# A change to a kernel

A Trainium2 kernel in raw Bass for eight cores. Each change is traced through the code before it is run; then its result is given, and at the end why.

## The inputs

From the reference program:

~~~python
D_MODEL = 2048
BATCH = 4
SEQ = 2048
DEPTH = 1
DEC_BATCH = 128
DEC_SEQ = 8
PAST_LEN = 8192
D_CONV = D_MODEL // 2
CONV_WIDTH = 3
HEAD_DIM = 64
N_HEADS = (D_MODEL // 2) // HEAD_DIM
N_KV_HEADS = N_HEADS // 4
GROUP = N_HEADS // N_KV_HEADS
D_ATTN = N_HEADS * HEAD_DIM
D_KV = N_KV_HEADS * HEAD_DIM
WINDOW = 128
NUM_BUCKETS = 32
MAX_DISTANCE = 128
D_FF = -(-8 * D_MODEL // (3 * 256)) * 256
EPS = 1e-6
SPLIT_SIZES = (D_CONV, D_CONV, D_CONV, D_ATTN, D_KV, D_KV, D_MODEL, D_MODEL)
D_IN_PROJ = 3 * D_CONV + D_ATTN + 2 * D_KV + 2 * D_MODEL
def setup_inputs(seed: int = 0) -> dict:
    key = jax.random.key(seed)
    ks = jax.random.split(key, 20)
    f32 = jnp.float32
    wc = min(WINDOW, PAST_LEN)
    def nrm(k, shape, scale):
        return jax.random.normal(k, shape, f32) * scale
    return {
        'x_prompt': nrm(ks[0], (BATCH, SEQ, D_MODEL), 1.0),
        'x_sample': nrm(ks[1], (DEC_BATCH, DEC_SEQ, D_MODEL), 1.0),
        'cache_k': nrm(ks[2], (DEPTH, DEC_BATCH, wc, N_KV_HEADS, HEAD_DIM), 1.0),
        'cache_v': nrm(ks[3], (DEPTH, DEC_BATCH, wc, N_KV_HEADS, HEAD_DIM), 1.0),
        'state_conv': nrm(ks[4], (DEPTH, DEC_BATCH, CONV_WIDTH - 1, D_CONV), 1.0),
        'rel_bias': nrm(ks[5], (NUM_BUCKETS, N_HEADS), 0.5),
        'w_in': nrm(ks[6], (DEPTH, D_MODEL, D_IN_PROJ), D_MODEL ** -0.5),
        'w_conv': nrm(ks[7], (DEPTH, CONV_WIDTH, D_CONV), CONV_WIDTH ** -0.5),
        'w_conv_out': nrm(ks[8], (DEPTH, D_CONV, D_MODEL), D_CONV ** -0.5),
        'sinks': nrm(ks[9], (DEPTH, N_HEADS), 0.5),
        'w_attn_out': nrm(ks[10], (DEPTH, D_ATTN, D_MODEL), D_ATTN ** -0.5),
        'w_o': nrm(ks[11], (DEPTH, D_MODEL, D_MODEL), D_MODEL ** -0.5),
        'g_mix': 1.0 + nrm(ks[12], (DEPTH, D_MODEL), 0.02),
        'g_ffn': 1.0 + nrm(ks[13], (DEPTH, D_MODEL), 0.02),
        'w_gate': nrm(ks[14], (DEPTH, D_MODEL, D_FF), D_MODEL ** -0.5),
        'w_up': nrm(ks[15], (DEPTH, D_MODEL, D_FF), D_MODEL ** -0.5),
        'w_down': nrm(ks[16], (DEPTH, D_FF, D_MODEL), D_FF ** -0.5),
        'g_final': 1.0 + nrm(ks[17], (D_MODEL,), 0.02),
    }
~~~

## The kernel

This version passes the check below. Parts that the changes do not touch are left out, as marked.

~~~python
import math
from contextlib import ExitStack
import numpy as np
import concourse.bass as bass
import concourse.mybir as mybir
from concourse.bass_utils import run_bass_kernel_spmd
F32 = mybir.dt.float32
BF16 = mybir.dt.bfloat16
AF = mybir.ActivationFunctionType
ALU = mybir.AluOpType
AX = mybir.AxisListType
D = 2048
DFF = 5632
DIN = 8704
NCORES = 8
TP = 1024
TS = 128
TR = TP + TS
EXT = TR + 128
# ... lines 20 to 22 left out
KC = D // 128
# ... lines 24 to 41 left out
def build():
# ... lines 43 to 47 left out
    x_ext = din("x_ext", [EXT, D])
# ... lines 49 to 63 left out
    sinks = din("sinks", [1, 16])
    ttab = din("ttab", [33, 383])
    trev = din("trev", [33, 383])
    hsel_d = din("hsel", [128, 16])
    ident_d = din("ident", [128, 128])
    hmask_d = din("hmask", [128, 1])
    y_out = dout("y", [TR, D])
# ... lines 71 to 78 left out
    with stack:
        arena = stack.enter_context(nc.sbuf_tensor("arena", [128, SB_BYTES // 2], BF16))
        psum = stack.enter_context(nc.psum_tensor("psum", [128, 8, 512], F32))
        def sem(name):
            return stack.enter_context(nc.semaphore(name))
        def at(off, shape, dt):
            n = 4 if dt == F32 else 2
            for s in shape:
                n *= s
            assert off % 64 == 0 and off + n <= SB_BYTES, (off, shape)
            ap = arena[:, off // 2:(off + n) // 2]
            if dt == F32:
                ap = ap.bitcast(F32)
            if len(shape) == 2:
                ap = ap.rearrange("p (a b) -> p a b", a=shape[0])
            elif len(shape) == 3:
                ap = ap.rearrange("p (a b c) -> p a b c", a=shape[0], b=shape[1])
            return ap
        def bank(b):
            return psum[:, b, :]
        def bank16(b):
            return psum[:, b, :].bitcast(BF16)
        def bcast_rows(ap2d, n):
            return bass.AP(ap2d.tensor, ap2d.offset, [[0, n]] + [list(x) for x in ap2d.ap[1:]])
        g_bc = at(0, [D], F32)
        ident_f = at(8192, [128], F32)
        ident_b = at(8704, [128], BF16)
        sink_bc = at(8960, [16], F32)
        hsel = at(9024, [16], F32)
        hmask = at(9088, [1], F32)
        wcv = at(9152, [3, 8], F32)
        stat = at(9280, [64], F32)
        sink_col = at(9536, [1], F32)
        tmp16 = at(9600, [16], F32)
        bias_s = at(9664, [136], F32)
        rel = at(10240, [16], F32)
        tt = at(10304, [383], F32)
        tr = at(11840, [383], F32)
        W0 = 13824
        wslots = [at(W0 + i * 8192, [4096], BF16) for i in range(NW)]
# ... lines 119 to 125 stand in the diff
        vz = at(KB(86), [10, 2, 2 * 128], BF16).rearrange("p t i (u c) -> p t i u c", u=2)
        bias_p = at(KB(96), [16, 256], F32)
        qbd = at(KB(112), [NSEQ, 2, 128], BF16)
        NX = 6
        xt = [at(KB(x), [D], F32) for x in (40, 48, 112, 120, 128, 136)]
        xn_b = [at(KB(58) + i * 4096, [D], BF16) for i in range(3)]
        tt_b = at(KB(56), [383], BF16)
        tr_b = at(KB(56) + 768, [383], BF16)
        rel_h = at(KB(56) + 1536, [16], BF16)
        rel_l = at(KB(56) + 1600, [16], BF16)
        rel_t = at(KB(56) + 1664, [16], F32)
        rel_j = at(KB(56) + 1792, [16], F32)
        g_row = at(KB(136), [D], F32)
        ones = at(KB(144), [128], F32)
        lt_h = at(KB(74), [8, 128], BF16)
        lt_l = at(KB(70), [8, 128], BF16)
        raw = [at(W0 + (2 + 2 * i) * 8192, [4096], F32) for i in range(2)]
        L2 = KB(120)
# ... lines 144 to 150 stand in the diff
        t1b = [at(L2 + 11072 + i * 2048, [512], F32) for i in range(2)]
        t2b = at(L2 + 15168, [512], F32)
        sct = at(KB(137), [1024], F32)
        cst_p = at(KB(137), [1024], F32)
        cst_s = at(KB(141), [1024], F32)
        kvo = [at(i * 2048, [512], F32) for i in range(2)]
        pn = at(4096, [NSEQ, 128], BF16)
        attnT = qT
        sbs = [at(KB(137) + i * 2048, [512], F32) for i in range(3)]
        pts = at(KB(143), [2, 2, 2 * 128], BF16).rearrange("p b u (k t) -> p b u k t", k=2)
        pbs = [at(10304 + i * 1024, [2, 256], BF16) for i in range(2)]
        pq = [at(12352 + i * 256, [128], BF16) for i in range(2)]
        hm_b = at(12864, [128], BF16)
        ptq = at(13120, [256], BF16)
        NVB = 10
# ... lines 166 to 170 left out
        mergedT = at(KB(76), [KC, TR], BF16)
# ... lines 172 to 174 left out
        hnT = at(KB(76), [KC, TR], BF16)
# ... lines 176 to 179 left out
        guT = [at(KB(121) - i * 9216, [4, TR], BF16) for i in range(2)]
# ... lines 181 to 185 left out
        K0, V0, Q0, CV0, GC0, GA0 = 0, 256, 512, 1536, 4608, 6656
        W_V, W_K, W_Q, W_CONV, W_MRG, W_O = 0, 1, 2, 6, 22, 46
        p_v, p_q, p_cb, p_mg, p_wo, p_gu, p_dn = (sem("p_" + n) for n in ("v", "q", "cb", "mg", "wo", "gu", "dn"))
        loads = [(0, p_v, 10)] * 2
        loads += [(1, p_q, (n + 1) * 6) for n in range(4)]
        loads += [(1, p_cb, (n // 2 + 1) * 3) for n in range(16)]
# ... lines 192 to 198 left out
        W_GU, W_DN = {}, {}
        for kind, j in PHASES:
            if kind == "gu":
                W_GU[j] = len(loads)
                loads += [(1, p_gu, (20 if n < 2 else 24) if j == 0 else (j * 2 + n // 2 + 1) * 12) for n in range(4)]
            else:
                W_DN[j] = len(loads)
                loads += [(1, p_dn, j * 36 + (n + 1) * 18) for n in range(2)]
        landed = []
        for n, (k, _, _) in enumerate(loads):
            landed.append(16 * k + (landed[n - NW] if n >= NW else 0))
        w_in_sem = [sem(f"w_landed{i}") for i in range(NW)]
        x_in = [sem(f"x_in{i}") for i in range(NX)]
        c_g, c_id, c_sk, c_hs, c_hm, c_tt, c_tr, c_rel = (sem("c_" + n) for n in ("g", "id", "sk", "hs", "hm", "tt", "tr", "rel"))
        c_wcv, c_sc = sem("c_wcv"), sem("c_sc")
# ... lines 214 to 220 stand in the diff
        v_cst = sem("v_cst")
        st_cst, st_kvo, st_win = sem("st_cst"), sem("st_kvo"), sem("st_win")
        p_l, v_t, v_m, a_e, v_r, v_n, p_t, a_p, p_o, a_o = (sem("at_" + n) for n in ("l", "t", "m", "e", "r", "n", "pt", "p", "po", "o"))
        ld_k, ld_v = sem("ld_k"), [sem(f"ld_v{i}") for i in range(NVB)]
        sp_b, sv_k, sv_t, sv_m, sv_p, sv_o, sa_e, sv_r, sv_n = (sem("sm_" + n) for n in ("b", "k", "t", "m", "p", "o", "e", "r", "n"))
        a_mg, v_mg = sem("a_mg"), sem("v_mg")
        h_in, v_wo = [sem(f"h_in{i}") for i in range(9)], sem("v_wo")
        c_g2, c_g3 = sem("c_g2"), sem("c_g3")
        m_sq, m_rs, m_xb, m_tp, m_ev0, m_ev1 = (sem("m_" + n) for n in ("sq", "rs", "xb", "tp", "ev0", "ev1"))
        ld_x = [sem("ld_x0"), sem("ld_x1")]
        m_sm = sem("m_sm")
        a_gu, v_gu, v_dn = sem("a_gu"), sem("v_gu"), sem("v_dn")
        v_nr, v_mr, v_fr = sem("v_nr"), sem("v_mr"), sem("v_fr")
        f_sq, f_rs, f_y, st_y = sem("f_sq"), sem("f_rs"), sem("f_y"), [sem(f"st_y{i}") for i in range(4)]
        v_ns = sem("v_ns")
# ... lines 236 to 244 left out
            place(turn_bank, m_ev0, r + 1)
            bank_read.append((m_ev1, r + 1))
        for g in range(36):
            place(wo_bank, v_wo, g + 1)
            if turn_after(g) is not None:
                place_turn(turn_after(g))
        for kind, j in PHASES[:-2]:
            for n in range(12 if kind == "gu" else 36):
                if kind == "gu":
                    place(gate_bank, a_gu, 12 * j + n + 1)
                    bank_read.append((v_gu, 12 * j + n + 1))
                    if j == 0 and n < 3:
                        place_turn(6 + n)
                else:
                    place(down_bank, v_dn, 36 * j + n + 1)
# ... lines 260 to 270 stand in the diff
                head_bank[kind, n] = 4 + len(head_read) % 4
                head_read.append({"b": [(b_cp, n + 1)], "v": [(v_v, n + 1)], "k": [(a_k, n + 1), (v_k, n + 1)]}[kind])
        main_read = [(a_q, 4 * m + d) for m in range(8) for d in (1, 2, 4)]
        for c in range(8):
            main_read.append((v_a, 3 * c + 1))
            for x in (1, 2):
                main_read += [(a_cc, 3 * c + x + 1), (v_u, 3 * c + x + 1), (v_a, 3 * c + x + 1)]
        def cv_bank(c, r):
            return bank((24 + 7 * c + r) % 3)
        NQS, NCS = 35, 104
        NSLOT = NQS + NCS
        NP, S0 = 64, 34
        def att_pair(s):
            return s // 8, s % 8, s // 32
        def q_cv(ap):
# ... lines 286 to 288 left out
        def v3(ap):
            return ap.rearrange("p (s t) -> p s t", t=8)
        block = stack.enter_context(nc.Block())
        @block.sync
        def _(e):
            def x_load(i):
                if i >= NX:
                    e.wait_ge(n_xb, i - NX + 1)
                e.dma_start(out=xt[i % NX], in_=x_ext[i * 128:(i + 1) * 128, :]).then_inc(x_in[i % NX], 16)
            def raw_load(i, c0):
                e.dma_start(out=raw[i].rearrange("p (k n) -> p k n", k=KC),
                            in_=w_in[:, c0:c0 + 256].rearrange("(k p) n -> p k n", p=128)).then_inc(ld_raw[i], 16)
            e.dma_start(out=g_row[0:1], in_=g_mix).then_inc(c_g, 16)
            e.dma_start(out=rel[0:33], in_=rel_ext).then_inc(c_rel, 16)
# ... lines 303 to 317 stand in the diff
                x_load(i)
            for j in range(3):
                e.dma_start(out=wcv[:, j, :], in_=w_conv[j:j + 1, :].rearrange("o (c p) -> p (o c)", p=128),
                            allow_slow_non_contiguous=True).then_inc(c_wcv, 16)
            e.wait_ge(n_xb, 6)
            e.dma_start(out=sct[0:32], in_=sc).then_inc(c_sc, 16)
            e.wait_ge(a_kvo, 1)
            e.dma_start(out=knp_out, in_=kvo[0][:, 0:256]).then_inc(st_kvo, 16)
            e.dma_start(out=vnp_out, in_=kvo[0][:, 256:512]).then_inc(st_kvo, 16)
            e.wait_ge(a_kvo, 2)
            for s in range(NSEQ):
                e.dma_start(out=ks_out[s, 120:128, :], in_=kvo[1][s * 8:(s + 1) * 8, 0:256]).then_inc(st_kvo, 16)
                e.dma_start(out=vs_out[s, 120:128, :], in_=kvo[1][s * 8:(s + 1) * 8, 256:512]).then_inc(st_kvo, 16)
            e.dma_start(out=ks_out[:, 0:120, :], in_=ck[:, 8:128, :]).then_inc(st_win, 16)
# ... lines 332 to 337 left out
            for i in range(9):
# ... lines 339 to 342 left out
                e.dma_start(out=g_bc, in_=bcast_rows(g_ffn, 128)).then_inc(c_g2, 16)
            e.wait_ge(m_xb, 9)
            e.dma_start(out=g_bc, in_=bcast_rows(g_fin, 128)).then_inc(c_g3, 16)
# ... lines 346 to 359 left out
        def _(e):
# ... lines 361 to 380 left out
            e.memset(ones[0:1], 1.0).then_inc(g_one, 1)
# ... lines 382 to 392 left out
            for qp in range(4):
                load(W_Q + qp, w_in, 0, KC, Q0 + qp * 256, 256)
# ... lines 395 to 426 left out
            for pair in range(8):
                n = W_MRG + 3 * pair
                load(n, w_in, 0, KC, GC0 + pair * 256, 256)
                load(n + 1, w_in, 0, KC, GA0 + pair * 256, 256)
                t, s = slot(n + 2)
                vy = t.rearrange("p (k n) -> p k n", k=KC)
# ... lines 433 to 443 left out
            for kind, j in PHASES:
                if kind == "gu":
                    for hp in range(2):
                        load(W_GU[j] + 2 * hp, w_g, 0, KC, j * 512 + hp * 256, 256)
                        load(W_GU[j] + 2 * hp + 1, w_u, 0, KC, j * 512 + hp * 256, 256)
# ... lines 449 to 452 left out
        def _(e):
# ... lines 454 to 457 left out
            def group(out, pairs):
                last = len(pairs) - 1
                for k, (l, r) in enumerate(pairs):
                    ins = e.matmul(out, lhsT=l, rhs=r, start=(k == 0), stop=(k == last))
                return ins
            head = 0
            def bias_chunk(bk, r):
                for sl in range(32):
                    s = r * 32 + sl
                    for j, rl_ in enumerate((rel_h, rel_l)):
                        ins = e.matmul(bk[:, sl * 16:(sl + 1) * 16], lhsT=tt_b[0:33, 255 - s:255 - s + 128],
                                       rhs=rl_[0:33, :], start=(j == 0), stop=(j == 1))
                ins.then_inc(b_mm, 1)
            def bias_sample(bk):
                e.wait_ge(v_setup, 23)
                for (c0, n, t0) in ((0, 128, 127), (128, 8, 255)):
                    for t_ in range(8):
                        for j, lt_ in enumerate((lt_h, lt_l)):
                            ins = e.matmul(bk[:, c0:c0 + n], lhsT=lt_[0:33, t_, :], rhs=tr_b[0:33, t0 - t_:t0 - t_ + n],
                                           start=(t_ == 0 and j == 0), stop=(t_ == 7 and j == 1))
                ins.then_inc(b_mm, 1)
            def head_work(kind, n):
                nonlocal head
                if head >= 4:
                    for read, count in head_read[head - 4]:
                        e.wait_ge(read, count)
                head += 1
                bk = bank(head_bank[kind, n])
                if kind == "b":
                    if n < 8:
                        bias_chunk(bk, n)
                    else:
                        bias_sample(bk)
                elif kind == "k":
# ... lines 492 to 498 stand in the diff
                else:
                    if n == 0:
                        e.wait_ge(g_cast, 1)
                        e.wait_ge(a_cast, 1)
                    e.wait_ge(n_ev0, n + 1)
                    e.wait_ge(n_ev1, n + 1)
                    if n >= 8:
                        group(bk[:, 0:256], [(xnT[:, k, n * 128:(n + 1) * 128], wk(W_K, KC)[:, k, :]) for k in range(KC)])
                    group(bk[:, 256:512], [(xnT[:, k, n * 128:(n + 1) * 128], wk(W_V, KC)[:, k, :]) for k in range(KC)]).then_inc(p_v, 1)
            e.wait_ge(c_g, 16)
            e.wait_ge(g_one, 1)
            for q in range(4):
                ins = e.matmul(bank(q), lhsT=ones[0:1], rhs=g_row[0:1, q * 512:(q + 1) * 512], start=True, stop=True)
            ins.then_inc(p_g, 1)
            e.wait_ge(v_setup, 5)
            for i in range(-1, 10):
# ... lines 515 to 521 stand in the diff
                        e.wait_ge(n_ev1, i - 1)
                    for c in range(KC):
                        o = bank16((i % 2) * 2 + c // 8)[:, (c % 8) * 128:(c % 8 + 1) * 128]
                        ins = e.transpose(out=o, in_=xn_b[i % 3][:, c * 128:(c + 1) * 128], identity=ident_b)
                    ins.then_inc(n_tp, 1)
                for kind, n in HEAD[i]:
                    head_work(kind, n)
            e.wait_ge(c_sc, 16)
            for c in range(8):
                ins = e.transpose(out=bank(3)[:, c * 32:(c + 1) * 32], in_=sct[0:32, c * 128:(c + 1) * 128],
                                  identity=ident_f[0:32, 0:32])
            ins.then_inc(p_st, 1)
            pos = 0
            def main_bank():
                nonlocal pos
# ... lines 537 to 546 left out
            def q_pairs(m, g):
                r0, n = G3[g]
                w3 = wk(W_Q + m // 2, KC)
                return [(w3[:, k, m % 2 * 128:(m % 2 + 1) * 128], xnT[:, k, 128 + r0:128 + r0 + n]) for k in range(KC)]
            def c_pairs(c, j, e0, n):
                w = [wslots[(W_CONV + 2 * c + kh) % NW][:, 0:8 * 384].rearrange("p (k n) -> p k n", k=8) for kh in range(2)]
                return [(w[k // 8][:, k % 8, j * 128:(j + 1) * 128], xnT[:, k, e0:e0 + n]) for k in range(KC)]
            def queries(m, i):
                if i == 0 and m % 2 == 0:
                    wait_load(W_Q + m // 2)
                if i in (0, 2, 4):
                    queries.bank = main_bank()
                if i == 4:
                    group(queries.bank[:, 0:128], q_pairs(m, 2)).then_inc(p_q, 1)
                else:
                    ins = half(queries.bank, q_pairs(m, i // 2), i % 2)
                    if i % 2 == 1:
                        ins.then_inc(p_q, 1)
            def conv(c, i):
                if i == 0:
# ... lines 567 to 577 stand in the diff
                    conv.bank = main_bank()
                ins = half(conv.bank, c_pairs(c, (1, 2, 0)[r], 128 + g * 512, 512), h)
                if h == 1:
                    ins.then_inc((p_cc, p_ch, p_cb)[r], 1)
            def logits(s):
                m, blk, i = att_pair(s)
                if blk == 0:
# ... lines 585 to 592 stand in the diff
                bk = bank(3 + s % 2).rearrange("p (u k) -> p u k", u=2)
                ins = e.matmul(bk[:, :, 1:256], lhsT=qT[:, m, blk * 128:(blk + 1) * 128], rhs=kz[:, i, :, blk * 128 + 1:blk * 128 + 256],
                               start=True, stop=(blk > 0))
                if blk == 0:
                    for u in range(2):
                        ins = e.matmul(bk[:, u, 1:128], lhsT=ident_b, rhs=hm_b[:, 0:127], start=False, stop=(u == 1))
                ins.then_inc(p_l, 1)
            def turn(s):
                e.wait_ge(v_n, 2 * s + 2)
                if s >= 2 and s % 2 == 0:
                    e.wait_ge(a_p, s // 2)
                elif s == 0:
                    e.wait_ge(a_kvo, 2)
                    e.wait_ge(v_v, 10)
                for u in range(2):
# ... lines 608 to 690 left out
            for pair in range(8):
                n = W_MRG + 3 * pair
                for ml in range(2):
                    for r0, w in G3:
# ... lines 695 to 697 left out
                        elif it == 0:
                            e.wait_ge(v_u, 24)
# ... lines 700 to 704 left out
                        group(bank(b0)[:, 0:w], [(wk(n, KC)[:, k, ms], xnT[:, k, 128 + r0:128 + r0 + w]) for k in range(KC)]).then_inc(p_mg, 1)
                        if it % 6 == 0:
                            wait_load(n + 1)
                        if it == 0:
                            e.wait_ge(v_a, 24)
                        group(bank(b0 + 1)[:, 0:w], [(wk(n + 1, KC)[:, k, ms], xnT[:, k, 128 + r0:128 + r0 + w]) for k in range(KC)]).then_inc(p_mg, 1)
                        if it % 6 == 0:
                            wait_load(n + 2)
                        group(bank(b0 + 2)[:, 0:w], [(wk(n + 2, KC)[:, k, ms], aT[:, k, r0:r0 + w]) for k in range(8)]).then_inc(p_mg, 1)
                        if it == 0:
                            e.wait_ge(v_cst, 2)
                        group(bank(b0 + 3)[:, 0:w], [(wk(n + 2, KC)[:, 8 + k, ms], attnT[:, k, r0:r0 + w]) for k in range(8)]).then_inc(p_mg, 1)
# ... lines 717 to 729 left out
            def turn_rows(r):
                e.wait_ge(m_xb, r + 1)
                for h in range(2):
                    bk = next_bank().bitcast(BF16)
                    for c in range(8):
                        ins = e.transpose(out=bk[:, c * 128:(c + 1) * 128], in_=hn_b[r % 2][:, (8 * h + c) * 128:(8 * h + c + 1) * 128], identity=ident_b)
# ... lines 736 to 739 left out
            for g, (i, nb) in enumerate(WO_ORDER):
# ... lines 741 to 750 left out
                group(next_bank(), [(mergedT[:, k, i * 128:(i + 1) * 128], wo(2 * nb + k // 8)[:, k % 8, :]) for k in range(KC)]).then_inc(p_wo, 1)
                if turn_after(g) is not None:
                    turn_rows(turn_after(g))
            def gate_up(j):
                for it in range(12):
# ... lines 756 to 762 left out
                    for u in range(2):
                        if mi % 2 == 0 and gi == 0:
                            wait_load(n + u)
                        group(next_bank()[:, 0:w], [(wk(n + u, KC)[:, k, ms], hnT[:, k, r0:r0 + w]) for k in range(KC)]).then_inc(p_gu, 1)
# ... lines 767 to 773 left out
            for kind, j in PHASES[:-2]:
                if kind == "gu":
                    gate_up(j)
                else:
                    e.wait_ge(v_gu, 12 * (j + 1))
                    for nb in range(4):
                        if nb % 2 == 0:
                            wait_load(W_DN[j] + nb // 2)
                        for i in range(9):
                            group(next_bank(), list(zip(rows(j, i), wd(j, nb)))).then_inc(p_dn, 1)
# ... lines 784 to 786 left out
            for i in range(9):
                if i % 4 == 0:
                    e.wait_ge(v_gu, 12 * NJ - 2 + i // 4)
                for nb in range(4):
                    group(next_bank(), list(zip(rows(NJ - 2, i) + rows(NJ - 1, i), wd(NJ - 2, nb) + wd(NJ - 1, nb)))).then_inc(p_dn, 1)
        @block.scalar
        def _(e):
            def square(i):
                e.wait_ge(x_in[i % NX], 16 * (i // NX + 1))
                if i >= 3:
                    e.wait_ge(n_tp, i - 2)
                e.activation(out=xn_b[i % 3], in_=xt[i % NX], func=AF.Square, accum_out=stat[:, i:i + 1]).then_inc(n_sq, 1)
                e.wait_ge(n_sq, i + 1)
                e.activation(out=stat[:, i:i + 1], in_=stat[:, i:i + 1], func=AF.Sqrt, scale=1.0 / D, bias=EPS).then_inc(n_rs, 1)
            def evict(i):
                e.wait_ge(n_tp, i + 1)
                e.activation(out=xnT[:, 0:8, i * 128:(i + 1) * 128], in_=bank16((i % 2) * 2).rearrange("p (c t) -> p c t", c=8),
# ... lines 804 to 810 stand in the diff
                    e.activation(out=kz[0:64, n % 2, 0, e0:e0 + ne], in_=bank(head_bank["k", n])[0:64, 0:ne], func=AF.Identity).then_inc(a_k, 1)
                elif kind == "v" and n >= 8:
                    e.wait_ge(n_xb, 10)
                    e.wait_ge(p_v, n + 1)
# ... lines 815 to 829 stand in the diff
                if i >= 1:
                    for kind, n in HEAD[i - 1]:
                        head_read_out(kind, n)
            for kind, n in HEAD[9]:
                head_read_out(kind, n)
            def queries(m, g):
                bk = bank((3 * m + g) % 3)
                e.wait_ge(p_q, 3 * m + g + 1)
                if g < 2:
                    e.activation(out=qT[:, m, g * 512:(g + 1) * 512], in_=bk, func=AF.Identity, scale=0.125).then_inc(a_q, 1)
                    return
                for u in range(2):
                    ps = slice(u * 64, (u + 1) * 64)
                    e.activation(out=qbd[ps, :, m // 4, m * 16 + u * 8:m * 16 + u * 8 + 8], in_=v3(bk[ps, 0:128]),
                                 func=AF.Identity, scale=0.125).then_inc(a_q, 1)
            def conv(c, i):
                x = {1: 0, 2: 0, 3: 1, 5: 1, 9: 2, 11: 2}.get(i)
                if x is None:
                    return
                n, off = 3 * c + x, (x - 1) * 512
                if i in (1, 3, 9):
                    if n >= 2:
# ... lines 852 to 858 stand in the diff
                else:
                    e.wait_ge(v_u, n + 1)
                    if n >= 2:
                        e.wait_ge(v_a, n - 1)
                    if x == 0:
                        e.activation(out=v3(t1b[n % 2][:, 0:128]), in_=us[:, :, 0:8], func=AF.Identity, scale=wcv[:, 0, c:c + 1]).then_inc(a_t1, 1)
                    else:
                        e.activation(out=t1b[n % 2], in_=ubuf[:, off:off + 512], func=AF.Identity, scale=wcv[:, 0, c:c + 1]).then_inc(a_t1, 1)
            def weights(s):
                st = 32 + s % 3 * 4
                for u in range(2):
                    sb = sbs[s % 3][:, u * 256:(u + 1) * 256]
                    if u == 0:
                        e.wait_ge(v_m, s + 1)
                    e.activation(out=sb, in_=sb, func=AF.Exp, bias=stat[:, st + u:st + u + 1],
                                 accum_out=stat[:, st + 2 + u:st + 3 + u]).then_inc(a_e, 1)
            def turned(q):
# ... lines 876 to 878 left out
                e.activation(out=pts.rearrange("p b u k t -> p (b u k t)"), in_=bank16(5), func=AF.Identity).then_inc(a_p, 1)
            def output(r):
                e.wait_ge(p_o, 2 * r + 2)
                m, b0 = r // 2, r % 2 * 512
                e.activation(out=attnT[:, m, b0:b0 + 512], in_=bank(6), func=AF.Identity).then_inc(a_o, 1)
# ... lines 884 to 928 left out
            def evict2(i):
                e.wait_ge(m_tp, i + 1)
                e.activation(out=hnT[:, 0:8, i * 128:(i + 1) * 128], in_=bank16(turn_bank[i]).rearrange("p (c t) -> p c t", c=8),
                             func=AF.Identity).then_inc(m_ev0, 1)
# ... lines 933 to 973 left out
        def _(e):
# ... lines 975 to 988 left out
            e.wait_ge(g_lt, 2)
            e.wait_ge(v_setup, 4)
            for lt_, rl_ in ((lt_h, rel_h), (lt_l, rel_l)):
                for t_ in range(8):
                    e.tensor_copy(out=lt_[0:33, t_, :].rearrange("p (h t) -> p h t", t=8)[:, :, t_], in_=rl_[0:33, :]).then_inc(v_setup, 1)
            def setup_rest():
                e.wait_ge(c_hs, 16)
                e.tensor_tensor(out=tmp16, in0=sink_bc, in1=hsel, op=ALU.mult).then_inc(v_setup, 1)
                e.wait_ge(v_setup, 24)
                e.tensor_reduce(out=sink_col, in_=tmp16, axis=AX.X, op=ALU.add).then_inc(v_setup, 1)
                e.wait_ge(c_hm, 16)
                e.tensor_scalar(out=hm_b, in0=ident_f, scalar1=0.0, scalar2=hmask[:, 0:1], op0=ALU.mult, op1=ALU.add).then_inc(v_setup, 1)
            def root(i):
                e.wait_ge(n_rs, i + 1)
# ... lines 1003 to 1009 stand in the diff
                e.scalar_tensor_tensor(out=xn_b[i % 3], in0=xt[i % NX], scalar=stat[:, i:i + 1], in1=g_bc, op0=ALU.mult, op1=ALU.mult).then_inc(n_xb, 1)
            def evict(i):
                e.wait_ge(n_tp, i + 1)
                e.tensor_copy(out=xnT[:, 8:16, i * 128:(i + 1) * 128],
                              in_=bank16((i % 2) * 2 + 1).rearrange("p (c t) -> p c t", c=8)).then_inc(n_ev1, 1)
            def bias_rows(r):
                e.wait_ge(b_mm, r + 1)
                bk = bank(head_bank["b", r]).rearrange("p (s h) -> p h s", h=16)
                if r == 0:
                    e.wait_ge(c_sk, 16)
                    e.tensor_copy(out=bias_p[:, :, 0], in_=sink_bc)
                    e.tensor_copy(out=bias_p[:, :, 1:32], in_=bk[:, :, 1:32]).then_inc(b_cp, 1)
                else:
                    e.tensor_copy(out=bias_p[:, :, r * 32:r * 32 + 32], in_=bk).then_inc(b_cp, 1)
            def bias_sample():
                e.wait_ge(b_mm, 9)
                e.tensor_copy(out=bias_s[:, 1:136], in_=bank(head_bank["b", 8])[:, 1:136])
                e.wait_ge(v_setup, 25)
                e.tensor_copy(out=bias_s[:, 0:1], in_=sink_col).then_inc(b_cp, 1)
            def head_read_out(kind, n):
                if kind == "b":
                    if n < 8:
                        bias_rows(n)
                    else:
                        bias_sample()
# ... lines 1035 to 1041 stand in the diff
                    e.tensor_copy(out=kz[64:128, n % 2, 1, e0:e0 + ne], in_=bk[64:128, 0:ne]).then_inc(v_k, 1)
                    return
                if n == 0:
                    e.wait_ge(g_z, 1)
                e.wait_ge(p_v, n + 1)
                if n >= 8:
                    e.wait_ge(a_kvo, n - 7)
                for h in range(2):
# ... lines 1050 to 1059 stand in the diff
                    root(i + 1)
                    scale(i + 1)
                if i < 10:
                    evict(i)
                if i == 0:
                    setup_rest()
# ... lines 1066 to 1071 stand in the diff
            e.wait_ge(v_st, 1)
            for b in (3, 4):
                ins = e.memset(bank(b).rearrange("p (u k) -> p u k", u=2)[:, :, 0:1], 0.0)
            ins.then_inc(v_z, 1)
            e.memset(bank(7)[:, 256:257], 0.0).then_inc(v_z, 1)
            def taps(n, c, u0, u1, u2, t1, t2):
                e.wait_ge(a_t1, n + 1)
                e.scalar_tensor_tensor(out=t2, in0=u1, scalar=wcv[:, 1, c:c + 1], in1=t1, op0=ALU.mult, op1=ALU.add).then_inc(v_s1, 1)
                e.wait_ge(v_s1, n + 1)
                e.scalar_tensor_tensor(out=t1, in0=u2, scalar=wcv[:, 2, c:c + 1], in1=t2, op0=ALU.mult, op1=ALU.add).then_inc(v_s2, 1)
            def conv(c, i):
# ... lines 1083 to 1095 stand in the diff
                    e.wait_ge(v_u, n + 1)
# ... lines 1097 to 1103 stand in the diff
                    e.wait_ge(a_cc, n + 1)
                    e.wait_ge(p_ch, 2 * c + x)
                    e.tensor_tensor(out=ubuf[:, 2 + off:514 + off], in0=csb[n % 2], in1=cv_bank(c, 3 * x - 1), op=ALU.mult).then_inc(v_u, 1)
                elif i in (6, 12):
                    x = 1 if i == 6 else 2
                    n, off = 3 * c + x, (x - 1) * 512
                    if x == 2:
                        e.wait_ge(v_u, n + 1)
                        e.tensor_copy(out=uo_p[:, c, :], in_=ubuf[:, TP:TP + 2]).then_inc(v_uo, 1)
                    taps(n, c, None, ubuf[:, off + 1:off + 513], ubuf[:, off + 2:off + 514], t1b[n % 2], t2b)
                if i == 7 or (i == 0 and c >= 1):
                    x, c = (1, c) if i == 7 else (2, c - 1)
                    n, off = 3 * c + x, (x - 1) * 512
                    e.wait_ge(v_s2, n + 1)
                    e.wait_ge(p_cb, n + 1)
                    e.tensor_tensor(out=aT[:, c, off:off + 512], in0=t1b[n % 2], in1=cv_bank(c, 3 * x), op=ALU.mult).then_inc(v_a, 1)
# ... lines 1120 to 1132 left out
            def scaled(s):
# ... lines 1134 to 1137 left out
                for u in range(2):
                    e.tensor_scalar(out=pbs[s % 2][:, u, 1:256], in0=sbs[s % 3][:, u * 256 + 1:(u + 1) * 256],
                                    scalar1=stat[:, st + 2 + u:st + 3 + u], scalar2=None, op0=ALU.mult).then_inc(v_n, 1)
            def sample(v):
# ... lines 1142 to 1151 left out
                if 0 <= q:
                    e.tensor_copy(out=attnT[:, :, TP + q * 8:TP + q * 8 + 8],
# ... lines 1154 to 1157 left out
            def sample_scaled(q):
# ... lines 1159 to 1161 left out
                e.tensor_scalar(out=pq[q % 2][:, 1:128], in0=sbq[:, 1:128], scalar1=stat[:, 45:46], scalar2=None, op0=ALU.mult).then_inc(sv_n, 1)
                e.tensor_scalar(out=pn[:, q, q * 8:q * 8 + 8], in0=sbq[:, 128:136], scalar1=stat[:, 45:46], scalar2=None, op0=ALU.mult).then_inc(sv_n, 1)
# ... lines 1164 to 1186 left out
            for it in range(48):
# ... lines 1188 to 1192 left out
                e.tensor_tensor(out=m0[:, 0:n], in0=sg[(it % 2) * 2][:, 0:n], in1=bank(b0 + 2)[:, 0:n], op=ALU.mult).then_inc(v_mg, 1)
                e.wait_ge(a_mg, 2 * it + 2)
                e.wait_ge(p_mg, 4 * it + 4)
                e.tensor_tensor(out=m1[:, 0:n], in0=sg[(it % 2) * 2 + 1][:, 0:n], in1=bank(b0 + 3)[:, 0:n], op=ALU.mult).then_inc(v_mg, 1)
# ... lines 1197 to 1208 left out
            def scale2(i):
# ... lines 1210 to 1216 left out
                e.scalar_tensor_tensor(out=hn_b[i % 2], in0=h_acc[:, i, :], scalar=stat[:, 16 + i:17 + i], in1=g_bc,
                                       op0=ALU.mult, op1=ALU.mult).then_inc(m_xb, 1)
# ... lines 1219 to 1238 left out
            def products(j):
                for n in range(12):
# ... lines 1241 to 1249 left out
                    e.tensor_tensor(out=guT[j % 2][:, mi, r0:r0 + w], in0=sgl[it % NSG][:, 0:w], in1=bank((gate_bank[it] + 1) % 8)[:, 0:w],
                                    op=ALU.mult).then_inc(v_gu, 1)
# ... lines 1252 to 1268 left out
            def final(i):
# ... lines 1270 to 1276 left out
                for q in range(4 if i == 8 else 1):
                    qs = slice(q * 512, (q + 1) * 512) if i == 8 else slice(0, D)
                    e.scalar_tensor_tensor(out=yt[i % 4][:, qs], in0=h_acc[:, i, qs], scalar=stat[:, 54 + i:55 + i], in1=g_bc[:, qs],
                                           op0=ALU.mult, op1=ALU.mult).then_inc(f_y, 1)
# ... lines 1281 to 1288 left out
def host_inputs(x_prompt, x_sample, cache_k, cache_v, state_conv, rel_bias, w_in, w_conv, w_conv_out,
                sinks, w_attn_out, w_o, g_mix, g_ffn, w_gate, w_up, w_down, g_final, cores=range(NCORES)):
# ... lines 1291 to 1293 left out
    hsel = np.zeros((128, 16), np.float32)
    hsel[np.arange(128), np.arange(128) // 8] = 1.0
# ... lines 1296 to 1303 left out
    shared = {
# ... lines 1305 to 1308 left out
        "rel_ext": rel_ext, "sinks": np.ascontiguousarray(f(sinks[0])[perm]).reshape(1, 16), "ttab": T, "trev": Trev, "hsel": hsel,
# ... lines 1310 to 1314 left out
    for c in cores:
        b, half = c // 2, c % 2
        x_ext = np.zeros((EXT, D), np.float32)
        if half == 1:
            x_ext[0:128] = xp[b, TP - 128:TP]
        x_ext[128:128 + TP] = xp[b, half * TP:(half + 1) * TP]
        x_ext[128 + TP:] = xs[c * NSEQ:(c + 1) * NSEQ].reshape(TS, D)
# ... lines 1322 to 1326 left out
        m["hmask"] = np.full((128, 1), 0.0 if half == 1 else NEG, np.float32)
        maps.append(m)
    return maps
def kernel(x_prompt, x_sample, cache_k, cache_v, state_conv, rel_bias, w_in, w_conv, w_conv_out,
           sinks, w_attn_out, w_o, g_mix, g_ffn, w_gate, w_up, w_down, g_final):
# ... lines 1332 to 1334 left out
    maps = host_inputs(x_prompt, x_sample, cache_k, cache_v, state_conv, rel_bias, w_in, w_conv, w_conv_out,
                       sinks, w_attn_out, w_o, g_mix, g_ffn, w_gate, w_up, w_down, g_final)
# ... lines 1337 to 1347 left out
    for c in range(NCORES):
# ... lines 1349 to 1351 left out
        y_prompt[b, half * TP:(half + 1) * TP] = y[0:TP]
        y_sample[c * NSEQ:(c + 1) * NSEQ] = y[TP:].reshape(NSEQ, 8, D)
# ... lines 1354 to 1361 left out
~~~

## The check

Each version is built for the chip and then run in the instruction-level simulator with its race detector on. The run must end, and the outputs must be finite and agree with the reference within bounds. A version can fail by a data race, a semaphore race, a deadlock, NaN or inf, wrong values, a read of memory that it has not written, or a refusal by the build. The simulator fills memory that was never written with NaN and refuses most reads of bytes that still belong to an earlier tile.

## Change 1, to the kernel above

~~~diff
--- before.py
+++ after.py
@@ -119,7 +119,7 @@
         R0 = 63488
         def KB(x):
             return R0 + int(x * 1024)
-        xnT = at(KB(0), [KC, EXT], BF16)
+        xnT = at(KB(0) - 64, [KC, EXT + 2], BF16)
         qT = at(KB(40), [8, TR], BF16)
         aT = at(KB(58), [8, TR], BF16)
         kz = at(KB(76), [2, 2, EXT], BF16)
@@ -144,7 +144,6 @@
         ubuf = at(L2, [TP + 2], F32)
         us = at(L2 + 4160, [NSEQ, 10], F32)
         uo_p = at(L2 + 4800, [8, 2], F32)
-        chal = at(L2 + 4864, [2], F32)
         uo_s = at(L2 + 4928, [8, 32], F32)
         scT = at(L2 + 5952, [8, 32], F32)
         csb = [at(L2 + 6976 + i * 2048, [512], F32) for i in range(2)]
@@ -214,7 +213,7 @@
         v_setup = sem("v_setup")
         n_sq, n_rs, n_xb, n_tp, n_ev0, n_ev1 = (sem("n_" + n) for n in ("sq", "rs", "xb", "tp", "ev0", "ev1"))
         b_mm, b_cp, g_lt = sem("b_mm"), sem("b_cp"), sem("g_lt")
-        g_one, p_g, a_g = sem("g_one"), sem("p_g"), sem("a_g")
+        g_one, p_g, v_g = sem("g_one"), sem("p_g"), sem("v_g")
         ld_raw, g_cast, a_cast = [sem("ld_rawv"), sem("ld_rawk")], sem("g_cast"), sem("a_cast")
         p_st, v_st, p_k, a_k, v_k, v_v, a_kvo, a_q, v_z, g_z = (sem(n) for n in ("p_st", "v_st", "p_k", "a_k", "v_k", "v_v", "a_kvo", "a_q", "v_z", "g_z"))
         p_cc, p_ch, a_cc, a_t1, v_hal, v_u, v_s1, v_s2, v_a, v_uo = (sem("cv_" + n) for n in ("cc", "ch", "ac", "t1", "hal", "u", "s1", "s2", "a", "uo"))
@@ -260,11 +259,10 @@
         for n in range(36):
             place(down_bank, v_dn, NT2 + n + 1)
         G3 = [(0, 512), (512, 512), (1024, 128)]
-        E3 = [(0, 512), (512, 512), (1024, 256)]
-        HEAD = {-1: [("b", r) for r in range(4)], 0: [("b", 4), ("b", 5)], 1: [("b", 6), ("b", 7)],
-                2: [("b", 8), ("v", 0), ("v", 1)], 3: [("v", 2), ("k", 0)], 4: [("k", 1), ("v", 3)], 5: [("v", 4)],
-                6: [("v", 5)], 7: [("v", 6)], 8: [("k", 2), ("v", 7)],
-                9: [("k", 3), ("k", 4), ("k", 5), ("v", 8), ("v", 9)]}
+        HEAD = {-1: [("b", 0), ("b", 1)], 0: [("b", 2), ("b", 3), ("b", 4)], 1: [("b", 5), ("b", 6), ("b", 7), ("v", 0), ("v", 1)],
+                2: [("b", 8), ("k", 0), ("k", 1)], 3: [("v", 2)], 4: [("v", 3), ("k", 2), ("k", 3)], 5: [("v", 4)],
+                6: [("v", 5), ("k", 4), ("k", 5)], 7: [("v", 6)], 8: [("v", 7), ("k", 6), ("k", 7)],
+                9: [("k", 8), ("k", 9), ("v", 8), ("v", 9)]}
         head_bank, head_read = {}, []
         for i in range(-1, 10):
             for kind, n in HEAD[i]:
@@ -303,15 +301,15 @@
             e.dma_start(out=tt[0:33], in_=ttab).then_inc(c_tt, 16)
             e.dma_start(out=tr[0:33], in_=trev).then_inc(c_tr, 16)
             e.dma_start(out=ident_f, in_=ident_d).then_inc(c_id, 16)
+            e.dma_start(out=sink_bc, in_=bcast_rows(sinks, 128)).then_inc(c_sk, 16)
             x_load(0)
+            e.dma_start(out=hsel, in_=hsel_d).then_inc(c_hs, 16)
+            e.dma_start(out=hmask, in_=hmask_d).then_inc(c_hm, 16)
             x_load(1)
             raw_load(0, V0)
-            e.dma_start(out=sink_bc, in_=bcast_rows(sinks, 128)).then_inc(c_sk, 16)
-            e.dma_start(out=hsel, in_=hsel_d).then_inc(c_hs, 16)
-            e.dma_start(out=hmask, in_=hmask_d).then_inc(c_hm, 16)
             x_load(2)
+            raw_load(1, K0)
             x_load(3)
-            raw_load(1, K0)
             x_load(4)
             e.wait_ge(p_g, 1)
             for i in range(5, 10):
@@ -492,7 +490,7 @@
                     if n == 0:
                         e.wait_ge(g_cast, 2)
                         e.wait_ge(a_cast, 2)
-                    e0, ne = E3[n // 2]
+                    e0, ne = n // 2 * 256, 256
                     e.wait_ge(n_ev0, (e0 + ne) // 128)
                     e.wait_ge(n_ev1, (e0 + ne) // 128)
                     group(bk[:, 0:ne], [(wk(W_K, KC)[:, k, n % 2 * 128:(n % 2 + 1) * 128], xnT[:, k, e0:e0 + ne]) for k in range(KC)]).then_inc(p_k, 1)
@@ -515,7 +513,7 @@
                 if i >= 0:
                     if i == 0:
                         e.wait_ge(v_setup, 7)
-                        e.wait_ge(a_g, 1)
+                        e.wait_ge(v_g, 1)
                     e.wait_ge(n_xb, i + 1)
                     if i >= 2:
                         e.wait_ge(n_ev0, i - 1)
@@ -567,11 +565,11 @@
                     wait_load(W_CONV + 2 * c)
                     wait_load(W_CONV + 2 * c + 1)
                     bk = main_bank()
-                    group(bk[:, 384:386], c_pairs(c, 1, 126, 2))
-                    group(bk[:, 386:388], c_pairs(c, 2, 126, 2))
-                    group(bk[:, 0:128], c_pairs(c, 1, 1152, 128))
-                    group(bk[:, 128:256], c_pairs(c, 2, 1152, 128))
-                    group(bk[:, 256:384], c_pairs(c, 0, 1152, 128)).then_inc(p_cb, 1)
+                    if c == 0:
+                        e.wait_ge(v_hal, 1)
+                    group(bk[:, 0:130], c_pairs(c, 1, 1152, 130))
+                    group(bk[:, 130:260], c_pairs(c, 2, 1152, 130))
+                    group(bk[:, 260:388], c_pairs(c, 0, 1152, 128)).then_inc(p_cb, 1)
                     return
                 g, r, h = (i - 1) // 6, (i - 1) % 6 // 2, (i - 1) % 2
                 if h == 0:
@@ -585,8 +583,8 @@
                     e.wait_ge(a_q, 4 * m + 2)
                 if s == 0:
                     e.wait_ge(v_setup, 26)
-                    e.wait_ge(a_k, 6)
-                    e.wait_ge(v_k, 6)
+                    e.wait_ge(a_k, 10)
+                    e.wait_ge(v_k, 10)
                     e.wait_ge(v_z, 1)
                 if s >= 2:
                     e.wait_ge(v_t, s - 1)
@@ -804,7 +802,7 @@
                              func=AF.Identity).then_inc(n_ev0, 1)
             def head_read_out(kind, n):
                 if kind == "k":
-                    e0, ne = E3[n // 2]
+                    e0, ne = n // 2 * 256, 256
                     if n == 0:
                         e.wait_ge(g_z, 2)
                     e.wait_ge(p_k, n + 1)
@@ -815,15 +813,13 @@
                     e.activation(out=kvo[n - 8], in_=bank(head_bank["v", n]), func=AF.Identity).then_inc(a_kvo, 1)
             e.wait_ge(c_rel, 16)
             e.activation(out=rel_j[0:33], in_=rel[0:33], func=AF.Square)
-            e.wait_ge(p_g, 1)
-            e.activation(out=g_bc, in_=psum[:, 0:4, :].rearrange("p b n -> p (b n)"), func=AF.Identity).then_inc(a_g, 1)
             def cast(w):
                 e.wait_ge(ld_raw[w], 16)
                 e.activation(out=wslots[w][:, 0:2048], in_=raw[w][:, 0:2048], func=AF.Identity).then_inc(a_cast, 1)
             square(0)
             for i in range(10):
-                if i in (1, 3):
-                    cast(i // 2)
+                if i in (1, 2):
+                    cast(i - 1)
                 if i + 1 < 10:
                     square(i + 1)
                 evict(i)
@@ -852,7 +848,7 @@
                         e.wait_ge(v_u, n - 1)
                     if x == 0:
                         e.wait_ge(p_cb, n + 1)
-                        e.activation(out=csb[n % 2][:, 0:128], in_=cv_bank(c, 0)[:, 0:128], func=AF.Identity).then_inc(a_cc, 1)
+                        e.activation(out=csb[n % 2][:, 0:130], in_=cv_bank(c, 0)[:, 0:130], func=AF.Identity).then_inc(a_cc, 1)
                     else:
                         e.wait_ge(p_cc, 2 * c + x)
                         e.activation(out=csb[n % 2], in_=cv_bank(c, 3 * x - 2), func=AF.Identity).then_inc(a_cc, 1)
@@ -1003,7 +999,7 @@
                 e.reciprocal(out=stat[:, i:i + 1], in_=stat[:, i:i + 1]).then_inc(v_nr, 1)
             def scale(i):
                 if i == 0:
-                    e.wait_ge(a_g, 1)
+                    e.wait_ge(v_g, 1)
                 e.wait_ge(v_nr, i + 1)
                 if i >= 3:
                     e.wait_ge(n_tp, i - 2)
@@ -1035,7 +1031,7 @@
                     return
                 bk = bank(head_bank[kind, n])
                 if kind == "k":
-                    e0, ne = E3[n // 2]
+                    e0, ne = n // 2 * 256, 256
                     if n == 0:
                         e.wait_ge(g_z, 2)
                     e.wait_ge(p_k, n + 1)
@@ -1050,10 +1046,11 @@
                     ins = e.tensor_copy(out=vz[:, n, :, h, h * 64:(h + 1) * 64],
                                         in_=bk[:, 256:512].rearrange("p (i u d) -> p i u d", i=2, u=2)[:, :, h, :])
                 ins.then_inc(v_v, 1)
-            head_read_out("b", 0)
+            e.wait_ge(p_g, 1)
+            e.tensor_copy(out=g_bc, in_=psum[:, 0:4, :].rearrange("p b n -> p (b n)")).then_inc(v_g, 1)
             root(0)
             scale(0)
-            for n in range(1, 4):
+            for n in range(2):
                 head_read_out("b", n)
             for i in range(11):
                 if i + 1 < 10:
@@ -1066,6 +1063,9 @@
                 else:
                     for kind, n in HEAD[i - 1]:
                         head_read_out(kind, n)
+            e.wait_ge(n_ev0, 10)
+            e.wait_ge(n_ev1, 10)
+            e.tensor_copy(out=xnT[:, :, EXT:EXT + 2], in_=xnT[:, :, 126:128]).then_inc(v_hal, 1)
             e.wait_ge(p_st, 1)
             e.tensor_copy(out=scT, in_=bank(3)[:, 0:256].rearrange("p (c j) -> p c j", c=8)).then_inc(v_st, 1)
             e.wait_ge(v_v, 10)
@@ -1083,13 +1083,11 @@
                 if i == 1:
                     n, bk = 3 * c, cv_bank(c, 0)
                     e.wait_ge(a_cc, n + 1)
-                    e.tensor_copy(out=chal, in_=bk[:, 384:386]).then_inc(v_hal, 1)
-                    e.tensor_copy(out=us[:, :, 0:2], in_=scT[:, c, :].rearrange("p (s j) -> p s j", j=2)).then_inc(v_hal, 1)
-                    e.tensor_tensor(out=us[:, :, 2:10], in0=v3(csb[n % 2][:, 0:128]), in1=v3(bk[:, 128:256]), op=ALU.mult).then_inc(v_u, 1)
-                    e.wait_ge(v_hal, 2 * c + 1)
+                    e.tensor_copy(out=us[:, :, 0:2], in_=scT[:, c, :].rearrange("p (s j) -> p s j", j=2))
+                    e.tensor_tensor(out=us[:, :, 2:10], in0=v3(csb[n % 2][:, 0:128]), in1=v3(bk[:, 130:258]), op=ALU.mult).then_inc(v_u, 1)
                     if c >= 1:
                         e.wait_ge(a_t1, n - 1)
-                    e.tensor_tensor(out=ubuf[:, 0:2], in0=chal, in1=bk[:, 386:388], op=ALU.mult)
+                    e.tensor_tensor(out=ubuf[:, 0:2], in0=csb[n % 2][:, 128:130], in1=bk[:, 258:260], op=ALU.mult)
                 elif i == 3:
                     n, bk = 3 * c, cv_bank(c, 0)
                     t1, t2 = v3(t1b[n % 2][:, 0:128]), v3(t2b[:, 0:128])
@@ -1097,7 +1095,7 @@
                     taps(n, c, us[:, :, 0:8], us[:, :, 1:9], us[:, :, 2:10], t1, t2)
                     e.tensor_copy(out=uo_s[:, c, :].rearrange("p (s j) -> p s j", j=2), in_=us[:, :, 8:10]).then_inc(v_uo, 1)
                     e.wait_ge(v_s2, n + 1)
-                    e.tensor_tensor(out=aT[:, c, TP:TR], in0=t1b[n % 2][:, 0:128], in1=bk[:, 256:384], op=ALU.mult).then_inc(v_a, 1)
+                    e.tensor_tensor(out=aT[:, c, TP:TR], in0=t1b[n % 2][:, 0:128], in1=bk[:, 260:388], op=ALU.mult).then_inc(v_a, 1)
                 elif i in (5, 11):
                     x = 1 if i == 5 else 2
                     n, off = 3 * c + x, (x - 1) * 512
~~~

### Trace

Step 1. Hunks in order.
- xnT: base moves down 64 bytes, rows become EXT + 2 columns.
- chal is removed.
- Semaphore a_g becomes v_g.
- E3 is removed and HEAD is rebuilt: ten k units of 256 columns instead of six, and a new spread over i.
- sync: sinks, hsel, hmask and raw_load(1) move.
- PE k unit: e0 = n // 2 * 256, ne = 256.
- PE transpose 0 waits v_g.
- PE conv i == 0: groups of 130, 130 and 128 columns, plus a v_hal wait.
- logits: a_k and v_k thresholds become 10.
- ACT: k ranges; the g_bc copy goes; casts run at i = 1, 2; csb copies 130 columns.
- DVE: scale waits v_g; k ranges; g_bc copy added; two pre-loop bias reads; new halo copy into xnT; conv i == 1 and i == 3 column offsets.

Step 2. xnT space. EXT = 1024 + 128 + 128 = 1280, so the size is 16 * 1282 * 2 = 41024 bytes. The base is 63488 - 64 = 63424 = 64 * 991, so the `off % 64` assert holds. The end is 63424 + 41024 = 104448, which equals KB(40), where qT and xt[0] begin. Below, raw[1] starts at slot 4 and spans two slots, ending at 13824 + 6 * 8192 = 62976. A seventh slot would have overlapped the old xnT, so six slots end at 62976, below 63424. No overlap.

Step 3. Halo columns: who writes 1280:1282 before conv reads them? DVE does `tensor_copy(out=xnT[:, :, EXT:EXT + 2], in_=xnT[:, :, 126:128]).then_inc(v_hal, 1)` after n_ev0 and n_ev1 reach 10, so both halves of block 0 have landed. PE waits `v_hal, 1` at c == 0, and later c follow on the same queue. c_pairs(c, 1, 1152, 130) spans 1152 to 1281, in bounds. The k units end at 8 // 2 * 256 + 256 = 1280 and never touch the halo.

Step 4. Conv bank. Columns 0:130, 130:260 and 260:388 occupy 1552 of 2048 bytes, with the three groups run one after another. DVE reads 130:258 (samples), 258:260 (halo) and 260:388, which matches. One p_cb increment at i == 0 keeps three per c.

Step 5. csb reuse. `ubuf[:, 0:2]` now reads csb[n % 2][:, 128:130] after the instruction that raises v_u to 3c+1. ACT's rewrite of that buffer, n = 3c+2, waits only v_u >= 3c+1. Is the late read covered? ACT at i == 5 first runs the t1 step, which waits v_u >= 3c+2. DVE raises that at its own i == 5, behind the ubuf write in a strict FIFO queue. ACT's i == 9 write comes after that wait, so the read is finished.

Step 6. The removed v_hal increments. The us[:, :, 0:2] copy now signals through the next DVE instruction's v_u. The Trainium skill's VectorE page says the next op does not start until the pipe empties, but warns that this is no visibility fence, so a wait is needed. ACT and the taps both wait v_u >= n+1, from an instruction after the copy. The `v_hal, 2 * c + 1` wait protected chal, which is gone.

Step 7. g_bc. DVE waits p_g, reads PSUM banks 0 to 3 and writes SBUF, which is legal for it. Transpose 0 into bank 0 waits v_g, and scale(0) waits v_g. HEAD[-1] uses banks 4 and 5. PE's p_g needs only c_g and g_one, so DVE can pass it.

Step 8. Sync order. x_load(0..4) has no slot wait. x_load(5) targets KB(136), which is g_row, and still follows `wait_ge(p_g, 1)`. The moved loads have their own semaphores.

Step 9. HEAD numbering. head_work at index h waits head_read[h - 4] when h >= 4, since four banks rotate. The indices are:
- i = -1: b0 = 0, b1 = 1.
- i = 0: b2 = 2, b3 = 3, b4 = 4.
- i = 1: b5 = 5, b6 = 6, b7 = 7, v0 = 8, v1 = 9.
- i = 2: b8 = 10, k0 = 11, k1 = 12.

HEAD[1] has five units over four banks, so its fifth needs the bank of its first. Does the reader reach b5 in time?

Step 10. DVE order. Before the loop it reads b0 and b1. Loop trip i runs root(i+1), scale(i+1), evict(i), then for i >= 1 the reads of HEAD[i - 1].
- Trip 0: evict(0) waits n_tp >= 1, then setup_rest.
- Trip 1: evict(1) waits n_tp >= 2, then reads b2, b3, b4, giving b_cp = 5.
- Trip 2: evict(2) does `e.wait_ge(n_tp, i + 1)`, that is n_tp >= 3, and only then reads b5 (b_cp = 6).

Step 11. PE order.
- i = 0: transposes, n_tp = 1; b4 waits b_cp 1, met.
- i = 1: transposes, n_tp = 2; b5 waits b_cp 2, b6 waits 3, b7 waits 4, v0 waits 5, all met by trip 1.
- v1, at head == 9, waits head_read[5] = (b_cp, 6).

n_tp reaches 3 only in PE's i = 2 transposes, which follow v1 on the queue. So PE waits for b_cp 6, DVE holds at n_tp 3 before raising it, and neither can move.

Step 12. Could another engine break the ring? b_cp is raised only in DVE's bias_rows and bias_sample; ACT's head_read_out handles only k and v; n_tp is raised only by PE's transposes. The order is program order on two in-order queues, so timing does not matter. The old list had five units only in HEAD[9], read at trip 10, where `if i < 10` skips the evict. The old HEAD[1] had two.

Step 13. Remaining units. No other trip before 9 has more than three units. k0 and k1 need blocks 0 and 1 and both casts, which ACT issues at i = 1, 2. HEAD[9]'s four units fit four banks. The logits threshold of 10 matches ten k increments per engine.

Step 14. The space, halo, csb and g_bc changes hold on the printed lines. The cycle between v1 on PE and evict(2) on DVE is certain on every schedule and is met in the head phase, before any output. The forecast is a deadlock.

Verdict before the run: it deadlocks (chance of passing: 3 in 100).

### Result

The version deadlocked.

~~~text
DeadlockException: Deadlock detected!
simulate(): machine quiescent with 5 timeline(s) still parked — deadlock:
  Core 0: DVE waits for PE, PE waits for DVE.
  Core 0: DVE is stuck at I-15886 (EventSemaphore, just before kernel.py:1009): n_tp (Sem133) is 2 and must be >= 3. PE I-1112 (Matmult, kernel.py:523) would add 1, but comes 37 instructions after I-1075, where PE is stuck; 7 more instructions would add to it.
  Core 0: PE is stuck at I-1075 (EventSemaphore, just before kernel.py:459): b_cp (Sem137) is 5 and must be >= 6. DVE I-15889 (TensorCopy, kernel.py:1019) would add 1, but comes 3 instructions after I-15886, where DVE is stuck; 3 more instructions would add to it.
  Core 0: PL is stuck at I-182 (EventSemaphore, just before kernel.py:395): n_xb (Sem132) is 4 and must be >= 10. DVE I-15905 (TensorScalarPtr, kernel.py:1006) would add 1, but comes 19 instructions after I-15886, where DVE is stuck; 5 more instructions would add to it.
  Core 0: ACT is stuck at I-14240 (EventSemaphore, just before kernel.py:801): n_tp (Sem133) is 2 and must be >= 3. PE I-1112 (Matmult, kernel.py:523) would add 1, but comes 37 instructions after I-1075, where PE is stuck; 7 more instructions would add to it.
  Core 0: SP is stuck at I-74 (EventSemaphore, just before kernel.py:321): n_xb (Sem132) is 4 and must be >= 6. DVE I-15905 (TensorScalarPtr, kernel.py:1006) would add 1, but comes 19 instructions after I-15886, where DVE is stuck; 5 more instructions would add to it.
~~~

## Trying a fix

Step 11 found this fault. The message's PE wait is v1's wait from head_read[5], with b_cp at 5 and 6 needed; its DVE wait is evict(2)'s, with n_tp at 2 and 3 needed. ACT also waits on n_tp; PL and SP wait on n_xb. HEAD[1] must hold four units, and only HEAD[1] has five.

~~~diff
--- before.py
+++ after.py
@@ -260,6 +260,6 @@
             place(down_bank, v_dn, NT2 + n + 1)
         G3 = [(0, 512), (512, 512), (1024, 128)]
-        HEAD = {-1: [("b", 0), ("b", 1)], 0: [("b", 2), ("b", 3), ("b", 4)], 1: [("b", 5), ("b", 6), ("b", 7), ("v", 0), ("v", 1)],
-                2: [("b", 8), ("k", 0), ("k", 1)], 3: [("v", 2)], 4: [("v", 3), ("k", 2), ("k", 3)], 5: [("v", 4)],
+        HEAD = {-1: [("b", 0), ("b", 1)], 0: [("b", 2), ("b", 3), ("b", 4)], 1: [("b", 5), ("b", 6), ("b", 7), ("v", 0)],
+                2: [("v", 1), ("b", 8), ("k", 0), ("k", 1)], 3: [("v", 2)], 4: [("v", 3), ("k", 2), ("k", 3)], 5: [("v", 4)],
                 6: [("v", 5), ("k", 4), ("k", 5)], 7: [("v", 6)], 8: [("v", 7), ("k", 6), ("k", 7)],
                 9: [("k", 8), ("k", 9), ("v", 8), ("v", 9)]}
~~~

v1 now follows the transposes that bring n_tp to 3, so evict(2) passes and b5 is read. No list exceeds four units, so each bank wait points to an earlier list. The order of the 29 units, and so each unit's bank and count, is unchanged. What remains is a fault hidden so far: a left-out wait on a_k or v_k, or a race in the new halo or csb reads. On the printed lines these hold, so a pass is likely. Chance of passing: 85 in 100.

The patched version passed the check.

The pass confirms that four units in `HEAD[1]` end the deadlock and that no second fault was hidden behind it in the simulator; it was not run on a chip. The patch cures the fault and gives up only the place of `v1` before the i = 2 transposes. "`HEAD[1]` must hold four units" is too strict: at most four is the bound. `v1` at the head of `HEAD[3]` would break the ring too.

## Why change 1 failed

A list of `HEAD` may hold at most four units wherever DVE reads it only after an `evict` that waits for PE's next transposes. That follows from `head_read[head - 4]`, from `e.wait_ge(n_tp, i + 1)` and from program order on the two queues. The old `HEAD[1]` held two units, which protected the same wait lines. A chip would hang too, though not run: the Trainium skill's page on debugging hangs names an unsatisfiable set of semaphore waits as a cause.

The trace in hindsight. The forecast of the trace was right, and steps 9 to 11 decided it. Step 2's six slots rest on an inference, since the line that sets `NW` is left out. The patched version keeps the halo columns, the `csb` offsets and the moved `g_bc` copy, and it passed, so the simulator met no fault in them; on a chip they are not run. The trace named no second fault.

To carry over. When units are regrouped between loop trips over a rotating set of banks, count the units per trip: a trip with more units than banks waits for a read of its own first unit, so check that the reader reaches it without needing the writer's next trip.
